# A change to a kernel

A Trainium2 kernel in Tile. Each change is traced through the code before it is run; then its result is given, and at the end why.

## The inputs

From the reference program:

~~~python
D_MODEL = 1024
BATCH = 1
SEQ = 256
DEPTH = 2
GRID_W = 64
CTX_LEN = 256
HEAD_DIM = D_MODEL // 16
FNET_GROUPS = 4
FNET_GROUP_DIM = D_MODEL // 8
FNET_WIDTH = FNET_GROUPS * FNET_GROUP_DIM
RET_HEADS = 4
RET_QK_DIM = HEAD_DIM
RET_V_DIM = 2 * HEAD_DIM
RET_CHUNK = 128
EVEN_SPLITS = (FNET_WIDTH,
               FNET_WIDTH + RET_HEADS * RET_QK_DIM,
               FNET_WIDTH + 2 * RET_HEADS * RET_QK_DIM,
               FNET_WIDTH + 2 * RET_HEADS * RET_QK_DIM + RET_HEADS * RET_V_DIM)
EVEN_IN_WIDTH = FNET_WIDTH + 2 * RET_HEADS * RET_QK_DIM + 2 * RET_HEADS * RET_V_DIM
EVEN_OUT_WIDTH = FNET_WIDTH + RET_HEADS * RET_V_DIM
DIFF_HEADS = 8
DIFF_V_DIM = 2 * HEAD_DIM
ODD_IN_WIDTH = 3 * DIFF_HEADS * 2 * HEAD_DIM
ODD_OUT_WIDTH = DIFF_HEADS * DIFF_V_DIM
Q_BLOCK = 128
ROPE_BASE = 10000.0
FFN_DIM = 256 * ((8 * D_MODEL // 3 + 255) // 256)
N_EXPERTS = 8
TOP_K = 2
EXPERT_DIM = 7 * D_MODEL // 2
N_MOD = 6
EPS = 1e-6
~~~

The reference program's inputs, by name, type and shape:

~~~text
x: float32 [1, 256, 1024]
c: float32 [1, 1024]
ctx: float32 [1, 256, 1024]
c_ctx: float32 [1024]
w_mod: float32 [2, 1024, 6144]
b_mod: float32 [2, 6144]
w_in_even: float32 [1, 1024, 2048]
w_out_even: float32 [1, 1024, 1024]
ret_decay_fwd: float32 [1, 4]
ret_decay_bwd: float32 [1, 4]
ffn_w1: float32 [1, 1024, 2816]
ffn_w3: float32 [1, 1024, 2816]
ffn_w2: float32 [1, 2816, 1024]
w_in_odd: float32 [1, 1024, 3072]
w_out_odd: float32 [1, 1024, 1024]
q_norm_gain: float32 [1, 64]
k_norm_gain: float32 [1, 64]
lambda_q1: float32 [1, 64]
lambda_k1: float32 [1, 64]
lambda_q2: float32 [1, 64]
lambda_k2: float32 [1, 64]
subln_gain: float32 [1, 128]
w_router: float32 [1, 1024, 8]
moe_w1: float32 [1, 8, 1024, 3584]
moe_w3: float32 [1, 8, 1024, 3584]
moe_w2: float32 [1, 8, 3584, 1024]
~~~

## The kernel

This version passes the check below. Parts that the changes do not touch are left out, as marked.

~~~python
import math
from collections import deque
from contextlib import ExitStack
import numpy as np
import concourse.bacc as bacc
import concourse.bass as bass
import concourse.tile as tile
from concourse import mybir
from concourse.bass_utils import run_bass_kernel_spmd
F32 = mybir.dt.float32
F32R = mybir.dt.float32r
U32 = mybir.dt.uint32
I32 = mybir.dt.int32
AF = mybir.ActivationFunctionType
ALU = mybir.AluOpType
AX = mybir.AxisListType
P = 128
D = 1024
KT = D // P
NC = 256
T = 512
FFN = 2816
NFT = FFN // P
EXP = 8
EDIM = 3584
NF = EDIM // 512
EPS = 1e-6
RAW, RAW0, RAWF, RAW2, RAW3, WS, WS2 = 4, 5, 3, 5, 5, 3, 1
MOE_S = 'V'
TURN = 7
FK = 7
KY = (2, 6)
QN = 4
PREP, GACT = 2, (0, 2)
TML = lambda V, G: [G, G, G, G]
LAM_INIT = 0.8 - 0.6 * float(np.exp(-0.3))
S_DEC, S_QG, S_QGS, S_KG, S_KGS, S_SUB, S_LAM, S_BMOD, S_C, S_WR, S_KC = np.cumsum(
    [0, 8, 64, 64, 64, 64, 1, 4, 96, 16, 64])
S_END = int(S_KC) + 1
C_ID, C_IO, C_TRI, C_RC, C_RS, C_R, C_END = np.cumsum([0, 128, 128, 128, 128, 128, 128])
def program(ctx, tc, a, out, upto=99, tap=None):
    nc = tc.nc
    global MOE
    V, S, G, TE = nc.vector, nc.scalar, nc.gpsimd, nc.tensor
    if tap is None:
        def tap(*_):
            pass
    def pool(name, bufs=1, **kw):
        return tc.tile_pool(name=name, bufs=bufs, **kw)
    MOE = [V if c == 'V' else G for c in MOE_S]
    ps = ctx.enter_context(pool("ps", 8, space=bass.MemoryType.PSUM))
    keep = ctx.enter_context(pool("keep"))
    rawp = ctx.enter_context(pool("raw", RAW))
    wsp = ctx.enter_context(pool("ws", WS))
    tmp = ctx.enter_context(pool("tmp", side="right"))
    early = ctx.enter_context(ExitStack())
    xs = [early.enter_context(pool("xc", side="right")).tile([P, KT, NC], F32, name="xc"),
          keep.tile([P, KT, NC], F32, name="xl")]
    def bank(name="ps"):
        return ps.tile([P, 512], F32, tag="ps", name=name)
    def t512(name):
        return tmp.tile([P, 512], F32, tag="t", name=name, bufs=6)
    def split(hi, lo, full, eng=None):
        S.copy(hi, full)
        (eng or V).tensor_tensor(lo, full, hi.bitcast(F32), op=ALU.subtract)
    def mm3(o, wh, wl, xh, xl, first, last, **kw):
        TE.matmul(o, wh, xh, start=first, stop=False, **kw)
        TE.matmul(o, wh, xl, start=False, stop=False, **kw)
        TE.matmul(o, wl, xh, start=False, stop=last, **kw)
    small = keep.tile([P, S_END], F32, name="small")
    nc.sync.dma_start(small, a["small"])
    const = keep.tile([P, int(C_RC)], F32, name="const")
    nc.scalar.dma_start(const, a["const"][:, :C_RC])
    sml = early.enter_context(pool("sml", side="right"))
    const2 = sml.tile([P, int(C_END - C_RC)], F32, name="const2")
# ... lines 76 to 79 left out
    ones = keep.tile([P, P], F32, name="ones")
    V.memset(ones, 1.0)
    ring, pairs, queue = [], [wsp] * WS, []
    def buffers(*pools):
        ring[:] = [p for p, n in pools for _ in range(n)]
    def load(src, parts=1):
        p = ring.pop(0)
        ring.append(p)
        t = p.tile([P, 2048], F32, tag="raw", name="raw")
        with tc.issue_after(queue[0].ins) if queue and queue[0] else ExitStack():
            for i in range(parts):
                c = slice(2048 // parts * i, 2048 // parts * (i + 1))
                d = nc.sync.dma_start(t[:, c], src[:, c])
        if queue:
            queue[0] = d
        return t
    class Stream:
        def __init__(self, ahead):
            self.todo, self.ready, self.split_, self.ahead, self.eng = deque(), deque(), deque(), ahead, [V]
            self.parts = 1
        def add(self, *srcs):
            self.todo.extend(srcs)
        def _more(self):
            src = self.todo.popleft()
            t = load(src, 1 if self.todo else self.parts)
            self.ready.extend((t, q) for q in range(2))
        def fetch(self, n=None):
            for _ in range(n or not self.ready):
                self._more()
        def prepare(self, n):
            while len(self.split_) < n and (self.ready or self.todo):
                self.fetch()
                t, q = self.ready.popleft()
                p = pairs.pop(0)
                pairs.append(p)
                hi = p.tile([P, 1024], F32R, tag="whi", name="whi")
                lo = p.tile([P, 1024], F32R, tag="wlo", name="wlo")
                self.eng.append(self.eng.pop(0))
                split(hi, lo, t[:, 1024 * q:1024 * (q + 1)], self.eng[-1])
                self.split_.append((hi, lo))
        def take(self, ahead=None):
            self.prepare(1 + (self.ahead if ahead is None else ahead))
            return self.split_.popleft()
    W = Stream(1)
    seq = [(e, f) for e in range(EXP) for f in range(NF)]
    def plan_experts():
        W.parts = 2
        for i, at in enumerate(seq + [None]):
            srcs = [a[n][at] for n in ("moe_w1", "moe_w3") if at]
            if i:
                srcs.append(a["moe_w2"][seq[i - 1]])
            W.add(*(b[:, 2048 * h:2048 * (h + 1)] for b in srcs for h in range(2)))
    silu_c = sml.tile([P, KT, 32], F32, name="silu_c")
    V.memset(silu_c, 0.0)
    S.activation(silu_c[:, :, 0:2], small[:, S_C:S_C + 16].rearrange("p (k s) -> p k s", s=2), AF.Silu)
    mods = [q.tile([P, 48, 2], F32, name=f"mods{l}") for l, q in enumerate((sml, keep))]
    def adaln(l, chunks):
        last = None
        def done(c, row):
            pt = bank("pt")
            for b in range(4):
                TE.transpose(pt[:, P * b:P * (b + 1)], row[:, P * b:P * (b + 1)], ident)
            red = tmp.tile([P, 4, 2], F32, tag="red", name="red", bufs=2)
            V.tensor_reduce(red, pt.rearrange("p (b j s) -> p b s j", b=4, j=4)[:, :, 0:2, :],
                            axis=AX.X, op=ALU.add)
            m = mods[l][:, 4 * c:4 * c + 4, :]
            bm = small[:, S_BMOD + 48 * l + 4 * c:S_BMOD + 48 * l + 4 * c + 4]
            V.tensor_tensor(m, red, bm.unsqueeze(2).to_broadcast([P, 4, 2]), op=ALU.add)
            if c // 2 in (1, 4):
                V.tensor_scalar_add(m, m, 1.0)
# ... lines 150 to 166 left out
    def adaln_first():
        for h in range(4):
# ... lines 169 to 180 left out
            red = tmp.tile([P, 4, 2], F32, tag="red", name="red", bufs=2)
# ... lines 182 to 189 left out
    def adaln_rows(l, blocks, sc, scr):
        for b in blocks:
            w = load(a["w_mod_t"][b])
            for i in range(2):
# ... lines 194 to 202 left out
                yield
    def run(steps, n=None):
        while n is None or n > 0:
            try:
                next(steps)
            except StopIteration:
                return
            if n is not None:
                n -= 1
    def mod(l, m, kt, s):
        return mods[l][:, 8 * m + kt, s:s + 1]
    def new_acc():
        return tmp.tile([P, T], F32, tag="acc", name="acc", bufs=1)
    def add_square(acc, kt, s, eng=V):
        c = slice(NC * s, NC * (s + 1))
        if kt == 0:
            S.activation(acc[:, c], xs[s][:, kt], AF.Square)
        else:
            sq = t512("sq")[:, :NC]
            S.activation(sq, xs[s][:, kt], AF.Square)
            eng.tensor_tensor(acc[:, c], acc[:, c], sq, op=ALU.add)
    def rsqrt(r, w, scale, src):
        h = tmp.tile([P, 8], F32, tag="rh", name="rh", bufs=2)[:, :w]
        V.tensor_scalar(h, src, 0.5 * scale, 0.5 * EPS, op0=ALU.mult, op1=ALU.add)
        yield
        yield from newton(r, w, h)
    def newton(r, w, h):
        g = tmp.tile([P, 8], F32, tag="rg", name="rg", bufs=2)[:, :w]
        V.tensor_scalar(r.bitcast(I32), h.bitcast(I32), -0.5, 1593268703.0 - 2.0 ** 31, op0=ALU.mult, op1=ALU.add)
        yield
        cols = [slice(i, i + 1) for i in range(w)] if w <= 2 else ()
        for _ in range(3):
            for c in cols:
                V.scalar_tensor_tensor(g[:, c], r[:, c], r[:, c], h[:, c], op0=ALU.mult, op1=ALU.mult)
            if not cols:
                V.tensor_mul(g, r, r)
                yield
                V.tensor_mul(g, g, h)
            yield
            for c in cols or (slice(0, w),):
                V.scalar_tensor_tensor(r[:, c], g[:, c], -1.5, r[:, c], op0=ALU.add, op1=ALU.mult)
            yield
    def rsqrt_act(r, w, scale, src):
        h = tmp.tile([P, 8], F32, tag="rh", name="rh", bufs=2)[:, :w]
        g = tmp.tile([P, 8], F32, tag="rg", name="rg", bufs=2)[:, :w]
        V.tensor_scalar(h, src, -0.5 * scale, -0.5 * EPS, op0=ALU.mult, op1=ALU.add)
        yield
        S.activation(g, h, AF.Ln, scale=-2.0)
        S.activation(r, g, AF.Exp, scale=-0.5)
        yield
        V.tensor_mul(g, r, r)
        yield
        V.tensor_mul(g, g, h)
        yield
        V.scalar_tensor_tensor(r, g, 1.5, r, op0=ALU.add, op1=ALU.mult)
        yield
    class Rstd:
        def __init__(self, src, n, cols, act=False):
            self.m, self.n, self.act = cols // P, n, act
            self.pt = bank("pt")
            for i in range(self.m):
                TE.matmul(self.pt[:, i:i + 1], src[:, P * i:P * (i + 1)], ones[:, 0:1], start=i == 0,
                          stop=i == self.m - 1, skip_group_check=True)
        def chain(self):
            m = self.m
            self.r = tmp.tile([P, 4], F32, tag="r4", name="r4", bufs=3)[:, :m]
            yield from (rsqrt_act if self.act else rsqrt)(self.r, m, 1.0 / self.n, self.pt[:, :m])
        def get(self):
            pr = bank("pr")[:, :P * self.m]
            for i in range(self.m):
                TE.matmul(pr[:, P * i:P * (i + 1)], self.r[:, i:i + 1].to_broadcast([P, P]), ident, start=i == 0,
                          stop=i == self.m - 1, skip_group_check=True)
            return pr
    def rstd_of(src, n, cols, act=False):
        r = Rstd(src, n, cols, act)
        run(r.chain())
        yield
        yield r.get()
    ends = {}
    def modulated(l, m, rstd, kts, kinds, hhi, hlo):
        for kt in kts:
            t = t512("nt")
            cs = [slice(NC * i, NC * (i + 1)) for i in range(len(kinds))]
            for c, s in zip(cs, kinds):
                V.scalar_tensor_tensor(t[:, c], xs[s][:, kt], mod(l, m + 1, kt, s), rstd[:, c],
                                       op0=ALU.mult, op1=ALU.mult)
                yield
            for c, s in zip(cs, kinds):
                shift = mod(l, m, kt, s)
                ends[S] = S.activation(hhi[:, kt, c], t[:, c], AF.Identity, bias=shift)
                ends[V] = V.scalar_tensor_tensor(hlo[:, kt, c], t[:, c], shift, hhi[:, kt, c].bitcast(F32),
                                                 op0=ALU.add, op1=ALU.subtract)
                yield
    def together(a, b):
        for _ in a:
            next(b, None)
        run(b)
    def normed_by(acc, n, cols, filler, n1, n2):
        run(filler, n1)
        steps = rstd_of(acc, n, cols)
        next(steps)
        run(filler, n2)
        return next(steps)
    def half_norms(l, m, acc, first=0):
        steps = rstd_of(acc[:, :NC], D, NC)
# ... lines 308 to 318 left out
    def residual(l, m, dt, po, acc, kinds=(0, 1), eng=V):
        for i, s in enumerate(kinds):
            V.scalar_tensor_tensor(xs[s][:, dt], po[:, NC * i:NC * (i + 1)], mod(l, m, dt, s), xs[s][:, dt],
                                   op0=ALU.mult, op1=ALU.add)
            if acc is not None:
                add_square(acc, dt, s, eng)
    def token_major(hhi, hlo, banks):
        banks.extend(bank("ptm") for _ in range(4))
        for q in range(4):
            wh, wl = W.take()
            for k2 in range(2):
# ... lines 330 to 336 left out
                yield
    def transposed(po, w, hh, hl, off=0):
        wh, wl = w
        for kt in range(KT):
            c = slice(off + P * kt, off + P * (kt + 1))
            mm3(po, wh[:, c], wl[:, c], hh(kt), hl(kt), kt == 0, kt == KT - 1)
# ... lines 343 to 366 left out
    hhi = act.tile([P, KT, T], F32R, tag="hhi", name="hhi")
    hlo = act.tile([P, KT, T], F32R, tag="hlo", name="hlo")
# ... lines 369 to 384 left out
    with ExitStack() as st:
        mix = st.enter_context(pool("mix"))
        qz = {n: mix.tile([P, 4, T], F32R, name=f"qz{n}") for n in "hl"}
        for n in "hl":
            G.memset(qz[n].bitcast(F32), 0.0)
        kT = {n: mix.tile([P, 2, T], F32R, name=f"kT{n}") for n in "hl"}
        yf = mix.tile([P, 4, T], F32, name="yf")
        fch = mix.tile([P, 1280], F32R, tag="ath", name="fch")
        fcl = mix.tile([P, 1280], F32R, tag="atl", name="fcl")
        uh = mix.tile([P, 4, 512], F32R, tag="tok", name="uh", bufs=2)
        ul = mix.tile([P, 4, 512], F32R, tag="tok", name="ul", bufs=2)
# ... lines 396 to 401 left out
        def four_a(gr):
            ah = mix.tile([P, 2, T], F32R, tag="fah", name="fah")
            al = mix.tile([P, 2, T], F32R, tag="fal", name="fal")
            for s in range(2):
                pa = bank("pa")
                for t2 in range(2):
                    d = slice(P * gr, P * (gr + 1))
                    n = slice(512 * t2, 512 * (t2 + 1))
                    mm3(pa, uh[:, 2 * s + t2, d], ul[:, 2 * s + t2, d], fch[:, n], fcl[:, n], t2 == 0, t2 == 1)
                pv = pa.rearrange("p (c n) -> p c n", c=2)
                split(ah[:, :, NC * s:NC * (s + 1)], al[:, :, NC * s:NC * (s + 1)], pv)
            return ah, al
        def four_b(gr, ah, al):
            py = bank("py")
            for c in range(2):
                m = slice(1024 + P * c, 1024 + P * (c + 1))
                mm3(py, fch[:, m], fcl[:, m], ah[:, c], al[:, c], c == 0, c == 1)
            S.copy(yf[:, gr], py)
# ... lines 420 to 430 left out
        lp = keep.tile([P, 2], F32, name="lp")
# ... lines 432 to 436 left out
        le = keep.tile([P, 2], F32, name="le")
        S.activation(le, pl[:, 0:2], AF.Exp)
        lam = keep.tile([P, 1], F32, name="lam")
# ... lines 440 to 442 left out
        sub = keep.tile([P, 1], F32, name="sub")
        V.tensor_scalar_mul(sub, small[:, S_SUB:S_SUB + 1], 1.0 - LAM_INIT)
        dec = small[:, S_DEC:S_DEC + 8]
        lg = mix.tile([P, 8], F32, name="lg")
        u = mix.tile([P, 8], F32, name="u")
        v2 = mix.tile([P, 8], F32, name="v2")
        w2 = mix.tile([P, 8], F32, name="w2")
        V.tensor_scalar_mul(u, dec, -1.0)
        V.tensor_tensor(u, u, dec, op=ALU.min)
# ... lines 452 to 463 left out
        masks = mix.tile([P, 4, 6, P], F32, name="masks")
        dist = mix.tile([P, 8, P], F32, tag="ath", name="dist")
# ... lines 466 to 471 left out
        for h in range(4):
            lf, lb = lg[:, h:h + 1], lg[:, 4 + h:5 + h]
            ex = mix.tile([P, 7, P], F32, tag="fah", name="ex")
# ... lines 475 to 490 left out
        tok = mix.tile([P, 4, 512], F32, tag="tok", name="qk", bufs=2)
# ... lines 492 to 530 left out
        vh = mix.tile([P, 4, 512], F32R, tag="tok", name="vh", bufs=2)
        vl = mix.tile([P, 4, 512], F32R, tag="tok", name="vl", bufs=2)
# ... lines 533 to 536 left out
        oms = [mix.tile([P, 2, T], F32, tag=f"fa{n}", name=f"om{n}") for n in "hl"]
# ... lines 538 to 541 left out
        def scores(h):
            ah = mix.tile([P, 1536], F32R, tag="ath", name="ah")
            al = mix.tile([P, 1536], F32R, tag="atl", name="al")
            for j, (c, i0) in enumerate(spans):
                n = T - i0
                pS = bank("pS")[:, :n]
                js = slice(P * j, P * (j + 1))
                mm3(pS, kT["h"][:, h // 2, js], kT["l"][:, h // 2, js],
                    qz["h"][:, h, i0:], qz["l"][:, h, i0:], True, True)
                t = t512("st")[:, :n]
                mk = masks[:, h].rearrange("p b i -> p (b i)")
                if j % 2 == 0:
                    V.tensor_mul(t, pS, mk[:, P:P + n])
                else:
                    V.tensor_mul(t[:, :NC], pS[:, :NC], mk[:, :NC])
                    if n > NC:
                        V.tensor_mul(t[:, NC:NC + P], pS[:, NC:NC + P], mk[:, 5 * P:6 * P])
                        V.tensor_mul(t[:, NC + P:], pS[:, NC + P:], mk[:, 3 * P:4 * P])
                split(ah[:, c], al[:, c], t)
            return ah, al
        def gate(h):
            pg = bank("pg")
            transposed(pg, W.take(), lambda k: hhi[:, k], lambda k: hlo[:, k])
            sg = t512("sg")
            S.activation(sg, pg, AF.Silu)
            return sg
# ... lines 568 to 591 left out
        mh = act.tile([P, KT, T], F32R, tag="hhi", name="mh")
        ml = act.tile([P, KT, T], F32R, tag="hlo", name="ml")
# ... lines 594 to 603 left out
        def first(kts):
            for kt in kts:
                c = slice(P * kt, P * (kt + 1))
                mm3(po, wh[:, c], wl[:, c], mh[:, kt], ml[:, kt], kt == 0, kt == KT - 1)
# ... lines 608 to 620 left out
    NG = NFT // 2
# ... lines 622 to 633 left out
    ws = [W.take() for _ in range(2)]
# ... lines 635 to 647 left out
    hhi = act.tile([P, KT, T], F32R, tag="hhi", name="hhi")
    hlo = act.tile([P, KT, T], F32R, tag="hlo", name="hlo")
# ... lines 650 to 654 left out
    sc = fs.tile([P, 2, D], F32, name="sc")
    nc.sync.dma_start(sc.rearrange("p s d -> p (s d)"), a["cc"].to_broadcast([P, 2 * D]))
    S.activation(sc, sc, AF.Silu)
    ad1v = adaln_rows(1, range(24), sc, fs.tile([P, D], F32, name="scr"))
    gg = []
    def ffn_hidden(ft):
        if ft >= NFT:
            return
        if ft % 2 == 0:
            gg.append(tuple(fp.tile([P, 2, T], F32R, tag=f"g{n}", name=f"g{n}") for n in "hl"))
# ... lines 665 to 707 left out
    ws = [W.take(3 - i) for i in range(4)]
    pairs.remove(wsf)
    for s in range(2):
        tk = slice(NC * s, NC * (s + 1))
        for dt in range(KT):
# ... lines 713 to 722 left out
            if s == 1 and dt == 6:
                hhi = act.tile([P, KT, T], F32R, tag="hhi", name="hhi")
                hlo = act.tile([P, KT, T], F32R, tag="hlo", name="hlo")
                norms.send((hhi, hlo))
    tap("x0b0", xs[0])
    tap("x0b1", xs[1])
    if upto <= 5:
        return
    sf.close()
    for g in range(4):
        W.add(*(a["w_in_odd"][i, g] for i in ((0, 1, 2) if g else (1, 0, 2))))
    W.add(*(a["w_out_odd"][g] for g in range(4)))
    with ExitStack() as st:
        at = st.enter_context(pool("att"))
        tabs = {}
        def tables():
          for nm, o in (("q", S_QG), ("k", S_KG)):
              t = at.tile([P, 2, 2, 64], F32, name=f"tab_{nm}")
              for i, (cc, g0) in enumerate(((rot_c, o), (rot_s, o + 64))):
                  V.tensor_tensor(t[:, i], cc.rearrange("p (t d) -> p t d", t=2),
                                  small[:, g0:g0 + 64].unsqueeze(1).to_broadcast([P, 2, 64]), op=ALU.mult)
              tabs[nm] = t
        oh = at.tile([P, KT, NC], F32R, name="oh")
        ol = at.tile([P, KT, NC], F32R, name="ol")
        def proj_halves(done):
            ws = [W.take(0)]
            with tc.issue_after(ends[S].ins):
                ws.append(W.take(0))
            for half in range(2):
                pb = bank("pp")
                for kt in range(KT):
                    wh, wl = ws[kt // 4]
                    c = slice(256 * (kt % 4), 256 * (kt % 4 + 1))
                    for i in range(2):
                        po = pb[:, 256 * i:256 * (i + 1)]
                        tk = slice(NC * half + P * i, NC * half + P * (i + 1))
                        kw = dict(skip_group_check=True)
                        TE.matmul(po, hhi[:, kt, tk], wh[:, c], start=kt == 0 and i == 0, stop=False, **kw)
                        TE.matmul(po, hhi[:, kt, tk], wl[:, c], start=False, stop=False, **kw)
                        TE.matmul(po, hlo[:, kt, tk], wh[:, c], start=False, stop=kt == KT - 1 and i == 1, **kw)
                    if half == 0 and kt in KY:
                        yield
                if half == 0:
                    first = pb
            done(0, first)
            done(1, pb)
            yield
        def proj(tiles, done):
            banks = [bank("pp") for _ in range(len(tiles) // 2)]
            for q in range(2):
                wh, wl = W.take()
                for k4 in range(4):
                    kt = 4 * q + k4
                    c = slice(256 * k4, 256 * (k4 + 1))
                    for i, tt in enumerate(tiles):
                        po = banks[i // 2][:, 256 * (i % 2):256 * (i % 2 + 1)]
                        tk = slice(P * tt, P * (tt + 1))
                        f, e = kt == 0 and i % 2 == 0, kt == KT - 1 and i % 2 == 1
                        kw = dict(skip_group_check=True)
                        TE.matmul(po, hhi[:, kt, tk], wh[:, c], start=f, stop=False, **kw)
                        TE.matmul(po, hhi[:, kt, tk], wl[:, c], start=False, stop=False, **kw)
                        TE.matmul(po, hlo[:, kt, tk], wh[:, c], start=False, stop=e, **kw)
                    yield
            for i, po in enumerate(banks):
                done(tiles[2 * i] // 2, po)
        def normed(nm, half, po):
            sq = t512("sq")
            S.activation(sq, po, AF.Square)
            r = t512("r")
            rv = r.rearrange("p (h d) -> p h d", d=64)
            x = po
            if half:
                t = t512("rt")
                p4, r4, t4 = (z.rearrange("p (t h d) -> p t h d", t=2, d=64) for z in (po, r, t))
                tab = tabs[nm]
                V.tensor_tensor(r4, p4, tab[:, 0].unsqueeze(2).to_broadcast([P, 2, 4, 64]), op=ALU.mult)
                for hf in range(2):
                    d, o = slice(32 * hf, 32 * hf + 32), slice(32 - 32 * hf, 64 - 32 * hf)
                    V.tensor_tensor(t4[:, :, :, d], p4[:, :, :, o],
                                    tab[:, 1, :, d].unsqueeze(2).to_broadcast([P, 2, 4, 32]), op=ALU.mult)
                V.tensor_add(r, r, t)
                x = r
            ss = tmp.tile([P, 8], F32, tag="ss", name="ss", bufs=3)
            V.tensor_reduce(ss, sq.rearrange("p (h d) -> p h d", d=64), axis=AX.X, op=ALU.add)
            run(rsqrt_act(ss, 8, 1.0 / 64, ss))
            V.tensor_tensor(rv, x.rearrange("p (h d) -> p h d", d=64), ss.unsqueeze(2).to_broadcast([P, 8, 64]),
                            op=ALU.mult)
            return r
        def heads(r):
            pt = bank("pt")
            for h in range(2):
                for i in range(2):
                    TE.transpose(pt[:, P * (2 * h + i):P * (2 * h + i + 1)],
                                 r[:, 256 * i + P * h:256 * i + P * (h + 1)], ident)
            return pt.rearrange("p (h t) -> p h t", h=2)
        class Group:
            def __init__(self, g):
                self.kT = {n: at.tile([P, 2, T], F32R, tag=f"kT{n}", name=f"kT{n}", bufs=2) for n in "hl"}
                self.v = {n: at.tile([P, 4, 256], F32R, tag=f"v{n}", name=f"v{n}", bufs=2) for n in "hl"}
                self.qT = {n: at.tile([P, 2, NC], F32R, tag=f"qT{n}", name=f"qT{n}", bufs=2) for n in "hl"}
                self.r = {}
                self.q = proj(range(2, 4), lambda half, po: self.norm("q", half, po))
                norm_k = lambda half, po: self.norm("k", half, po)
                self.k = proj(range(4), norm_k) if g else proj_halves(norm_k)
                self.vs = proj(range(4), self.values)
            def norm(self, nm, half, po):
                self.r[nm, half] = normed(nm, half, po)
            def values(self, half, po):
                pv = po.rearrange("p (t c) -> p t c", t=2)
                split(self.v["h"][:, 2 * half:2 * half + 2], self.v["l"][:, 2 * half:2 * half + 2], pv)
            def keys(self, half):
                pt = heads(self.r["k", half])
                tk = slice(NC * half, NC * (half + 1))
                kh, kl = (self.kT[n][:, :, tk] for n in "hl")
                if half:
                    split(kh, kl, pt)
                else:
                    kc = small[:, S_KC:S_KC + 1]
                    S.mul(kh, pt, kc)
                    V.scalar_tensor_tensor(kl, pt, kc, kh.bitcast(F32), op0=ALU.mult, op1=ALU.subtract)
            def queries(self):
                pt = heads(self.r["q", 1])
                S.mul(self.qT["h"], pt, 0.125)
                V.scalar_tensor_tensor(self.qT["l"], pt, 0.125, self.qT["h"].bitcast(F32),
                                       op0=ALU.mult, op1=ALU.subtract)
        class Attend:
            def __init__(self, g, grp):
                self.g, self.grp, self.probs = g, grp, {}
                self.aT = [None, None]
                self.po = None
            def scores(self, h, qt):
                es, rs_ = [], []
                qT, kT = self.grp.qT, self.grp.kT
                qs = slice(P * qt, P * (qt + 1))
                pS = [bank("pS") for _ in range(2)]
                for i, (x, y) in enumerate(("hh", "hl", "lh")):
                    for m in range(2):
                        rows = slice(64 * m, 64 * m + 64)
                        TE.matmul(pS[m], qT[x][rows, h, qs], kT[y][rows, h], start=i == 0, stop=i == 2)
                for m in range(2):
                    mx = tmp.tile([P, 1], F32, tag="mx", name="mx", bufs=4)
                    V.tensor_reduce(mx, pS[m], axis=AX.X, op=ALU.max, negate=True)
                    ex = t512("ex")
                    sm = tmp.tile([P, 1], F32, tag="sm", name="sm", bufs=4)
                    S.activation(ex, pS[m], AF.Exp, bias=mx, accum_out=sm)
                    V.reciprocal(sm, sm)
                    es.append(ex)
                    rs_.append(sm)
                V.tensor_mul(rs_[1], rs_[1], lam)
                S.mul(es[1], es[1], rs_[1])
                V.scalar_tensor_tensor(es[0], es[0], rs_[0], es[1], op0=ALU.mult, op1=ALU.subtract)
                self.probs[h, qt] = es[0]
            def turn(self, h, qt):
                if qt == 0:
                    self.aT[h] = {n: at.tile([P, 4, NC], F32R, tag=f"aT{n}", name=f"aT{n}", bufs=2) for n in "hl"}
                pt = bank("pt")
                for kt in range(4):
                    TE.transpose(pt[:, P * kt:P * (kt + 1)], self.probs[h, qt][:, P * kt:P * (kt + 1)], ident)
                qs = slice(P * qt, P * (qt + 1))
                split(self.aT[h]["h"][:, :, qs], self.aT[h]["l"][:, :, qs], pt.rearrange("p (k q) -> p k q", k=4))
            def mix(self, h):
                if h == 0:
                    self.po = bank("po")
                e = slice(P * h, P * (h + 1))
                v, aT = self.grp.v, self.aT[h]
                for kt in range(4):
                    mm3(self.po[:, NC * h:NC * (h + 1)], v["h"][:, kt, e], v["l"][:, kt, e],
                        aT["h"][:, kt], aT["l"][:, kt], kt == 0, kt == 3)
            def finish(self, hs=(0, 1)):
                c = slice(NC * hs[0], NC * (hs[-1] + 1))
                n = NC * len(hs)
                sq = t512("sq")[:, :n]
                S.activation(sq, self.po[:, c], AF.Square)
                t = t512("ot")[:, :n]
                S.mul(t, self.po[:, c], sub)
                yield
                steps = rstd_of(sq, P, n, True)
                next(steps)
                yield
                V.tensor_mul(t, t, next(steps))
                c = slice(2 * self.g + hs[0], 2 * self.g + hs[-1] + 1)
                tv = t.rearrange("p (h t) -> p h t", t=NC)
                split(oh[:, c], ol[:, c], tv)
                yield
        def out_proj(g):
            for q in range(2):
                wh, wl = W.take()
                for dt in range(4 * q, 4 * q + 4):
                    for j in range(2):
                        part(2 * g + j, dt, wh, wl)
                yield
        def part(h, dt, wh, wl):
            c = slice(512 * (h % 2) + P * (dt % 4), 512 * (h % 2) + P * (dt % 4 + 1))
            po = pos[dt // 2][:, NC * (dt % 2):NC * (dt % 2 + 1)]
            f, e = h == 0 and dt % 2 == 0, h == KT - 1 and dt % 2 == 1
            kw = dict(skip_group_check=True)
            TE.matmul(po, wh[:, c], oh[:, h], start=f, stop=False, **kw)
            TE.matmul(po, wh[:, c], ol[:, h], start=False, stop=False, **kw)
            TE.matmul(po, wl[:, c], oh[:, h], start=False, stop=e, **kw)
        def after(n, f):
            with tc.issue_after(ends[n].ins):
                f()
        W.eng = [V]
        grp = Group(0)
        run(grp.k, 1)
        run(norms, 1)
        after(S, lambda: W.prepare(1))
        run(grp.k, 1)
        run(norms)
        after(V, tables)
        run(grp.k)
        run(grp.q)
        wr = small[:, S_WR:S_WR + 64].rearrange("p (k e) -> p k e", e=EXP)
        sw = t512("sw")[:, :KT * EXP].rearrange("p (k e) -> p k e", e=EXP)
        V.tensor_tensor(sw, wr, mods[1][:, 8 * 3:8 * 4, 1:2].to_broadcast([P, KT, EXP]), op=ALU.mult)
        sr = t512("sr")[:, :EXP]
        V.tensor_reduce(sr, sw.rearrange("p k e -> p e k"), axis=AX.X, op=ALU.add)
        ps_ = bank("ps")
        TE.matmul(ps_[:, 0:EXP], ones, sr, start=True, stop=True)
        V.tensor_tensor(wr, wr, mods[1][:, 8 * 4:8 * 5, 1:2].to_broadcast([P, KT, EXP]), op=ALU.mult)
        cst = keep.tile([P, EXP], F32, name="cst")
        V.tensor_copy(cst, ps_[:, 0:EXP])
        fin = iter(())
        for g in range(4):
            at_ = Attend(g, grp)
            v = grp.vs
            run(v, 4)
            grp.keys(0)
            grp.queries()
            grp.keys(1)
            run(v, 1)
            at_.scores(0, 0)
            run(fin)
            run(v, 1)
            at_.scores(0, 1)
            run(v)
            if g == 3:
                break
            nx = grp = Group(g + 1)
            q, k = nx.q, nx.k
            at_.turn(0, 0)
            at_.scores(1, 0)
            run(q, 4)
            at_.turn(0, 1)
            at_.scores(1, 1)
            run(q)
            at_.mix(0)
            at_.turn(1, 0)
            run(k, 2)
            at_.turn(1, 1)
            run(k, 1)
            at_.mix(1)
            fin = at_.finish()
            run(fin, 1)
            run(k, 4)
            run(fin, 1)
            run(k)
        early.close()
        raw2 = ctx.enter_context(pool("raw2", RAW2, side="right", reuse_waits="tile"))
        W.fetch(len(W.todo))
        buffers((raw2, RAW2), (rawp, RAW))
# ... lines 984 to 986 left out
        W.fetch(1)
        o = (z for g in range(3) for z in out_proj(g))
        pos = [bank("po") for _ in range(4)]
        at_.turn(0, 0)
        at_.scores(1, 0)
        run(o, 1)
        at_.turn(0, 1)
        at_.scores(1, 1)
        at_.mix(0)
        fin = at_.finish((0,))
        run(fin, 1)
        run(o, 1)
        at_.turn(1, 0)
        run(o, 1)
        run(fin)
        at_.turn(1, 1)
        run(o, 1)
        at_.mix(1)
        fin = at_.finish((1,))
        run(fin, 1)
        run(o)
        run(fin, 1)
        ws = [W.take(0) for _ in range(2)]
        W.eng = [G]
        W.prepare(PREP)
        xT = {}
        def sums(dt):
            for tt in range(2):
                x_ = xs[1][:, dt, P * tt:P * (tt + 1)]
                TE.matmul(pl[:, 8 * tt:8 * (tt + 1)], x_, wr[:, dt], start=dt == tt == 0, stop=dt == KT - 1 and tt == 1,
                          skip_group_check=True)
        def turned(dt):
            if dt % 4 == 0:
                for tt in range(2):
                    xT[tt, dt // 4] = bank("xT")
            for tt in range(2):
                m = TE.transpose(xT[tt, dt // 4][:, P * (dt % 4):P * (dt % 4 + 1)], xs[1][:, dt, P * tt:P * (tt + 1)],
                                 ident)
            return m
# ... lines 1026 to 1029 left out
        sqs = keep.tile([P, 3, 2], F32, name="sqs")
        hh = keep.tile([P, 2], F32, name="hh")
        cuts = (0, 4, 8)
        def squares(i):
            d, e = cuts[i:i + 2]
            c = slice(P * (d % 4), P * ((e - 1) % 4 + 1))
            for tt in range(2):
                sq = t512("sq")
                m = S.activation(sq[:, c], xT[tt, d // 4][:, c], AF.Square, accum_out=sqs[:, i, tt:tt + 1])
            if i:
                V.scalar_tensor_tensor(hh, sqs[:, i], 0.5 / D, hh, op0=ALU.mult, op1=ALU.add)
            else:
                V.tensor_scalar(hh, sqs[:, 0], 0.5 / D, 0.5 * EPS, op0=ALU.mult, op1=ALU.add)
            return m
# ... lines 1044 to 1074 left out
    rstd = mo.tile([P, 2], F32, name="rstd")
    run(newton(rstd, 2, hh))
    lg2 = mo.tile([P, 2, EXP], F32, name="lg2")
# ... lines 1078 to 1082 left out
    m8 = mo.tile([P, 2, 8], F32, name="m8")
    ix = mo.tile([P, 2, 8], U32, name="ix")
    fx = mo.tile([P, 2, 8], F32, name="fx")
# ... lines 1086 to 1089 left out
    ohs = [mo.tile([P, 2, EXP], F32, name=f"oh{i}") for i in range(2)]
    sel = mo.tile([P, 2, EXP], F32, name="sel")
# ... lines 1092 to 1100 left out
    rk = mo.tile([P, 2, EXP], F32, name="rk")
    V.scalar_tensor_tensor(rk, pk[:, 0:16].rearrange("p (t e) -> p t e", t=2), 1.0, sel, op0=ALU.add, op1=ALU.mult)
    hot = mo.tile([P, 2, 2, P], F32R, name="hot")
    def one_hots(p2):
        for tt in range(2):
            for i in range(2):
                V.tensor_scalar(hot[:, tt, i], io, rk[:, tt, 2 * p2 + i:2 * p2 + i + 1], None, op0=ALU.is_equal)
    one_hots(0)
    tm = {n: mo.tile([P, 2, D], F32R, name=f"tm{n}") for n in "hl"}
# ... lines 1110 to 1118 left out
    comb = mo.tile([P, 2, EXP], F32, name="comb")
    most_i = mo.tile([P, 1], I32, name="most_i")
    def gates():
        g2 = mo.tile([P, 2, 2], F32, name="g2")
# ... lines 1123 to 1134 left out
        mc = mo.tile([P, 1], F32, name="mc")
        V.tensor_reduce(mc, pc[:, 0:8], axis=AX.X, op=ALU.max)
        V.tensor_copy(most_i, mc)
    pT = mo.tile([P, 2, NC], F32R, name="pT")
    gs = mo.tile([P, EXP], F32, name="gs")
    def slots_back(p2):
        pt = bank("pt")
        for i in range(4):
            TE.transpose(pt[:, P * i:P * (i + 1)], hot[:, i % 2, i // 2].bitcast(F32), ident)
        S.copy(pT, pt.rearrange("p (e t) -> p e t", e=2))
        pg = bank("pg")
        for e in range(2):
            for tt in range(2):
                TE.matmul(pg[:, e:e + 1], hot[:, tt, e].bitcast(F32), comb[:, tt, 2 * p2 + e:2 * p2 + e + 1],
                          start=tt == 0, stop=tt == 1)
        V.tensor_copy(gs[:, 2 * p2:2 * p2 + 2], pg[:, 0:2])
    ep = ctx.enter_context(pool("exp"))
    def part_of(pg, d2, n):
        for i in range(2):
            dt = 2 * d2 + i
            for tt in range(2):
                TE.matmul(pg[:, NC * i:NC * (i + 1)], tm[n][:, tt, P * dt:P * (dt + 1)],
                          hot[:, tt].rearrange("p e s -> p (e s)"), start=n == "h" and tt == i == 0,
                          stop=n == "l" and tt == i == 1, skip_group_check=True)
    def gather(p2, first=False):
        res = {n: ep.tile([P, KT, 2 * P], F32R, tag=f"x{n}", name=f"x{n}") for n in "hl"}
# ... lines 1161 to 1183 left out
    def experts(x0, then=None):
        xg, py, gTs = {}, {}, {}
        def hidden(po, e):
# ... lines 1187 to 1198 left out
            return ms
        def turn(i, sl, m=None):
            pt = bank("pt")
            with tc.issue_after(getattr(m, "ins", m)) if m else ExitStack():
                for k in range(4):
                    TE.transpose(pt[:, P * k:P * (k + 1)], sl[:, P * k:P * (k + 1)], ident)
            gT = {n: t512(f"g{n}").bitcast(F32R).rearrange("p (k s) -> p k s", k=4) for n in "hl"}
            split(gT["h"], gT["l"], pt.rearrange("p (k s) -> p k s", k=4))
            gTs[i] = gT
        def finish(i):
            e, f = seq[i]
            if f == 0:
                py[e] = [bank("py") for _ in range(2)]
            gT = gTs.pop(i)
            for ft in range(4):
                wh, wl = W.take()
                first, last = f == 0 and ft == 0, f == NF - 1 and ft == 3
                for n in range(2):
                    for g, w in (("h", wh), ("h", wl), ("l", wh)):
                        TE.matmul(py[e][n], gT[g][:, ft], w[:, 512 * n:512 * (n + 1)], start=first and g == "h" and w is wh,
                                  stop=last and g == "l")
        def rows(e):
            ys = []
            for n in range(2):
                yh, yl = (t512(f"y{z}").bitcast(F32R) for z in "hl")
                S.mul(yh, py[e][n], gs[:, e:e + 1])
                V.scalar_tensor_tensor(yl, py[e][n], gs[:, e:e + 1], yh.bitcast(F32), op0=ALU.mult, op1=ALU.subtract)
                ys.append((yh, yl))
            return ys
        def scatter(e, ys):
            for dt in range(KT):
                po = bank("po")[:, :NC]
                yh, yl = ys[dt // 4]
                c = slice(P * (dt % 4), P * (dt % 4 + 1))
                TE.matmul(po, yh[:, c], pT[:, e % 2], start=True, stop=False)
                TE.matmul(po, yl[:, c], pT[:, e % 2], start=False, stop=True)
                residual(1, 5, dt, po, None, (1,))
                if e == EXP - 1 and dt % 2:
                    nc.sync.dma_start(out[:, NC * (dt - 1):NC * (dt + 1)],
                                      xs[1][:, dt - 1:dt + 1].rearrange("p k t -> p (k t)"))
# ... lines 1239 to 1300 left out
def lay_out(inputs):
    g = {k: np.asarray(v) for k, v in inputs.items()}
    def cont(v):
        return np.ascontiguousarray(v)
    def kmajor(w, halves=2):
        n = w.shape[1] // 512
        k = KT // halves
        return cont(w.reshape(halves, k, P, n, 512).transpose(3, 0, 2, 1, 4)).reshape(n, halves, P, k * 512)
    def cmajor(w):
        n = w.shape[1] // 256
        return cont(w.reshape(KT, P, n, 2, P).transpose(2, 1, 3, 0, 4)).reshape(n, P, 2048)
# ... lines 1312 to 1322 left out
    s[:, S_KC] = np.tile(g["k_norm_gain"][0], 2)
# ... lines 1324 to 1347 left out
def kernel(**inputs):
    arrays = lay_out(inputs)
    nc = bacc.Bacc("TRN2", target_bir_lowering=False, num_devices=1)
    a = {n: nc.dram_tensor(n, v.shape, F32, kind="ExternalInput").ap() for n, v in arrays.items()}
    out = nc.dram_tensor("out", (P, KT * NC), F32, kind="ExternalOutput").ap()
    with tile.TileContext(nc) as tc, ExitStack() as ctx:
        program(ctx, tc, a, out)
    r = run_bass_kernel_spmd(nc, [arrays], core_ids=[0])
    y = np.asarray(r.results[0]["out"]).reshape(P, KT, NC)
    return np.ascontiguousarray(y.transpose(2, 1, 0)).reshape(1, NC, D)
~~~

## The check

Each version is built for the chip and then run in the instruction-level simulator with its race detector on. The run must end, and the outputs must be finite and agree with the reference within bounds. A version can fail by a data race, a semaphore race, a deadlock, NaN or inf, wrong values, a read of memory that it has not written, or a refusal by the build. The simulator fills memory that was never written with NaN and refuses most reads of bytes that still belong to an earlier tile. Tile gives a tile its slot at its first write; tiles of one tag take their slots in the order in which the code first writes them, while other ready work may be reordered; a deadlock over slots is found when the kernel is built.

## Change 1, to the kernel above

~~~diff
--- before.py
+++ after.py
@@ -242,39 +242,25 @@
             for c in cols or (slice(0, w),):
                 V.scalar_tensor_tensor(r[:, c], g[:, c], -1.5, r[:, c], op0=ALU.add, op1=ALU.mult)
             yield
-    def rsqrt_act(r, w, scale, src):
-        h = tmp.tile([P, 8], F32, tag="rh", name="rh", bufs=2)[:, :w]
-        g = tmp.tile([P, 8], F32, tag="rg", name="rg", bufs=2)[:, :w]
-        V.tensor_scalar(h, src, -0.5 * scale, -0.5 * EPS, op0=ALU.mult, op1=ALU.add)
-        yield
-        S.activation(g, h, AF.Ln, scale=-2.0)
-        S.activation(r, g, AF.Exp, scale=-0.5)
-        yield
-        V.tensor_mul(g, r, r)
-        yield
-        V.tensor_mul(g, g, h)
-        yield
-        V.scalar_tensor_tensor(r, g, 1.5, r, op0=ALU.add, op1=ALU.mult)
-        yield
     class Rstd:
-        def __init__(self, src, n, cols, act=False):
-            self.m, self.n, self.act = cols // P, n, act
+        def __init__(self, src, n, cols):
+            self.m, self.n = cols // P, n
             self.pt = bank("pt")
             for i in range(self.m):
                 TE.matmul(self.pt[:, i:i + 1], src[:, P * i:P * (i + 1)], ones[:, 0:1], start=i == 0,
                           stop=i == self.m - 1, skip_group_check=True)
         def chain(self):
             m = self.m
-            self.r = tmp.tile([P, 4], F32, tag="r4", name="r4", bufs=3)[:, :m]
-            yield from (rsqrt_act if self.act else rsqrt)(self.r, m, 1.0 / self.n, self.pt[:, :m])
+            self.r = tmp.tile([P, 4], F32, tag="r4", name="r4", bufs=2)[:, :m]
+            yield from rsqrt(self.r, m, 1.0 / self.n, self.pt[:, :m])
         def get(self):
             pr = bank("pr")[:, :P * self.m]
             for i in range(self.m):
                 TE.matmul(pr[:, P * i:P * (i + 1)], self.r[:, i:i + 1].to_broadcast([P, P]), ident, start=i == 0,
                           stop=i == self.m - 1, skip_group_check=True)
             return pr
-    def rstd_of(src, n, cols, act=False):
-        r = Rstd(src, n, cols, act)
+    def rstd_of(src, n, cols):
+        r = Rstd(src, n, cols)
         run(r.chain())
         yield
         yield r.get()
@@ -742,6 +728,7 @@
                   V.tensor_tensor(t[:, i], cc.rearrange("p (t d) -> p t d", t=2),
                                   small[:, g0:g0 + 64].unsqueeze(1).to_broadcast([P, 2, 64]), op=ALU.mult)
               tabs[nm] = t
+        qzs = [{n: at.tile([P, 2, 2, NC], F32R, name=f"qz{n}{i}") for n in "hl"} for i in range(2)]
         oh = at.tile([P, KT, NC], F32R, name="oh")
         ol = at.tile([P, KT, NC], F32R, name="ol")
         def proj_halves(done):
@@ -804,7 +791,7 @@
                 x = r
             ss = tmp.tile([P, 8], F32, tag="ss", name="ss", bufs=3)
             V.tensor_reduce(ss, sq.rearrange("p (h d) -> p h d", d=64), axis=AX.X, op=ALU.add)
-            run(rsqrt_act(ss, 8, 1.0 / 64, ss))
+            run(rsqrt(ss, 8, 1.0 / 64, ss))
             V.tensor_tensor(rv, x.rearrange("p (h d) -> p h d", d=64), ss.unsqueeze(2).to_broadcast([P, 8, 64]),
                             op=ALU.mult)
             return r
@@ -819,7 +806,7 @@
             def __init__(self, g):
                 self.kT = {n: at.tile([P, 2, T], F32R, tag=f"kT{n}", name=f"kT{n}", bufs=2) for n in "hl"}
                 self.v = {n: at.tile([P, 4, 256], F32R, tag=f"v{n}", name=f"v{n}", bufs=2) for n in "hl"}
-                self.qT = {n: at.tile([P, 2, NC], F32R, tag=f"qT{n}", name=f"qT{n}", bufs=2) for n in "hl"}
+                self.qz = qzs[g % 2]
                 self.r = {}
                 self.q = proj(range(2, 4), lambda half, po: self.norm("q", half, po))
                 norm_k = lambda half, po: self.norm("k", half, po)
@@ -842,9 +829,13 @@
                     V.scalar_tensor_tensor(kl, pt, kc, kh.bitcast(F32), op0=ALU.mult, op1=ALU.subtract)
             def queries(self):
                 pt = heads(self.r["q", 1])
-                S.mul(self.qT["h"], pt, 0.125)
-                V.scalar_tensor_tensor(self.qT["l"], pt, 0.125, self.qT["h"].bitcast(F32),
-                                       op0=ALU.mult, op1=ALU.subtract)
+                for m in range(2):
+                    rows = slice(64 * m, 64 * m + 64)
+                    hi = self.qz["h"][rows, :, m]
+                    S.mul(hi, pt[rows], 0.125)
+                    V.scalar_tensor_tensor(self.qz["l"][rows, :, m], pt[rows], 0.125, hi.bitcast(F32),
+                                           op0=ALU.mult, op1=ALU.subtract)
+        exs = deque(range(4))
         class Attend:
             def __init__(self, g, grp):
                 self.g, self.grp, self.probs = g, grp, {}
@@ -852,19 +843,20 @@
                 self.po = None
             def scores(self, h, qt):
                 es, rs_ = [], []
-                qT, kT = self.grp.qT, self.grp.kT
+                qz, kT = self.grp.qz, self.grp.kT
                 qs = slice(P * qt, P * (qt + 1))
-                pS = [bank("pS") for _ in range(2)]
-                for i, (x, y) in enumerate(("hh", "hl", "lh")):
-                    for m in range(2):
-                        rows = slice(64 * m, 64 * m + 64)
-                        TE.matmul(pS[m], qT[x][rows, h, qs], kT[y][rows, h], start=i == 0, stop=i == 2)
                 for m in range(2):
+                    pS = bank("pS")
+                    mm3(pS, qz["h"][:, h, m, qs], qz["l"][:, h, m, qs], kT["h"][:, h], kT["l"][:, h], True, True)
                     mx = tmp.tile([P, 1], F32, tag="mx", name="mx", bufs=4)
-                    V.tensor_reduce(mx, pS[m], axis=AX.X, op=ALU.max, negate=True)
-                    ex = t512("ex")
+                    V.tensor_reduce(mx, pS, axis=AX.X, op=ALU.max, negate=True)
+                    if self.g < 3 and m == 0:
+                        exs.rotate(1)
+                        ex = xs[0][:, 2 * exs[0]:2 * exs[0] + 2].rearrange("p k t -> p (k t)")
+                    else:
+                        ex = t512("ex")
                     sm = tmp.tile([P, 1], F32, tag="sm", name="sm", bufs=4)
-                    S.activation(ex, pS[m], AF.Exp, bias=mx, accum_out=sm)
+                    S.activation(ex, pS, AF.Exp, bias=mx, accum_out=sm)
                     V.reciprocal(sm, sm)
                     es.append(ex)
                     rs_.append(sm)
@@ -896,7 +888,7 @@
                 t = t512("ot")[:, :n]
                 S.mul(t, self.po[:, c], sub)
                 yield
-                steps = rstd_of(sq, P, n, True)
+                steps = rstd_of(sq, P, n)
                 next(steps)
                 yield
                 V.tensor_mul(t, t, next(steps))
@@ -930,18 +922,12 @@
         run(grp.k, 1)
         run(norms)
         after(V, tables)
+        with tc.issue_after(ends[V].ins):
+            for z in qzs:
+                for n in "hl":
+                    G.memset(z[n].bitcast(F32), 0.0)
         run(grp.k)
         run(grp.q)
-        wr = small[:, S_WR:S_WR + 64].rearrange("p (k e) -> p k e", e=EXP)
-        sw = t512("sw")[:, :KT * EXP].rearrange("p (k e) -> p k e", e=EXP)
-        V.tensor_tensor(sw, wr, mods[1][:, 8 * 3:8 * 4, 1:2].to_broadcast([P, KT, EXP]), op=ALU.mult)
-        sr = t512("sr")[:, :EXP]
-        V.tensor_reduce(sr, sw.rearrange("p k e -> p e k"), axis=AX.X, op=ALU.add)
-        ps_ = bank("ps")
-        TE.matmul(ps_[:, 0:EXP], ones, sr, start=True, stop=True)
-        V.tensor_tensor(wr, wr, mods[1][:, 8 * 4:8 * 5, 1:2].to_broadcast([P, KT, EXP]), op=ALU.mult)
-        cst = keep.tile([P, EXP], F32, name="cst")
-        V.tensor_copy(cst, ps_[:, 0:EXP])
         fin = iter(())
         for g in range(4):
             at_ = Attend(g, grp)
@@ -952,31 +938,41 @@
             grp.keys(1)
             run(v, 1)
             at_.scores(0, 0)
+            run(v, 1)
             run(fin)
-            run(v, 1)
             at_.scores(0, 1)
             run(v)
             if g == 3:
                 break
             nx = grp = Group(g + 1)
             q, k = nx.q, nx.k
+            at_.scores(1, 0)
+            run(q, 3)
             at_.turn(0, 0)
-            at_.scores(1, 0)
-            run(q, 4)
-            at_.turn(0, 1)
             at_.scores(1, 1)
             run(q)
+            at_.turn(0, 1)
             at_.mix(0)
+            run(k, 2)
             at_.turn(1, 0)
-            run(k, 2)
+            run(k, 1)
             at_.turn(1, 1)
             run(k, 1)
             at_.mix(1)
             fin = at_.finish()
             run(fin, 1)
-            run(k, 4)
-            run(fin, 1)
             run(k)
+            if g == 0:
+                wr = small[:, S_WR:S_WR + 64].rearrange("p (k e) -> p k e", e=EXP)
+                sw = t512("sw")[:, :KT * EXP].rearrange("p (k e) -> p k e", e=EXP)
+                V.tensor_tensor(sw, wr, mods[1][:, 8 * 3:8 * 4, 1:2].to_broadcast([P, KT, EXP]), op=ALU.mult)
+                sr = t512("sr")[:, :EXP]
+                V.tensor_reduce(sr, sw.rearrange("p k e -> p e k"), axis=AX.X, op=ALU.add)
+                ps_ = bank("ps")
+                TE.matmul(ps_[:, 0:EXP], ones, sr, start=True, stop=True)
+                V.tensor_tensor(wr, wr, mods[1][:, 8 * 4:8 * 5, 1:2].to_broadcast([P, KT, EXP]), op=ALU.mult)
+                cst = keep.tile([P, EXP], F32, name="cst")
+                V.tensor_copy(cst, ps_[:, 0:EXP])
         early.close()
         raw2 = ctx.enter_context(pool("raw2", RAW2, side="right", reuse_waits="tile"))
         W.fetch(len(W.todo))
@@ -987,12 +983,12 @@
         W.fetch(1)
         o = (z for g in range(3) for z in out_proj(g))
         pos = [bank("po") for _ in range(4)]
-        at_.turn(0, 0)
         at_.scores(1, 0)
         run(o, 1)
+        at_.turn(0, 0)
         at_.turn(0, 1)
+        at_.mix(0)
         at_.scores(1, 1)
-        at_.mix(0)
         fin = at_.finish((0,))
         run(fin, 1)
         run(o, 1)
~~~

### Trace

1. The hunks, in order.
- `rsqrt_act` is removed. `Rstd` and `rstd_of` lose `act`, and tag `r4` goes from 3 buffers to 2.
- `qzs` is added to pool `att`: four tiles of [P, 2, 2, 256] F32R.
- `normed` uses `rsqrt` on `ss` with width 8.
- `Group` drops tag `qT` and takes `qzs[g % 2]`. `queries` writes rows 0-63 for m = 0 and rows 64-127 for m = 1.
- `exs` is added. `scores` takes one bank per m, contracts all 128 rows, and for g < 3, m = 0 puts `ex` in `xs[0]`.
- `finish` calls `rstd_of` without `True`.
- `G.memset` of the four `qz` tiles is added after `tables`. The `wr/sw/sr/ps_/cst` block leaves this place.
- The loop over g is reordered: one `run(fin, 1)` goes, `run(k, 4)` goes, and the `sw` block now stands after `run(k)` when g == 0.
- The g = 3 tail delays `turn(0, 0)` and puts `mix(0)` before `scores(1, 1)`.

2. `rsqrt` on width 8. `h` is written from `src` before `newton` writes `r`, so `ss` as both is safe. With w = 8, `cols` is empty, so `g = r*r`, `g = g*h`, `r = (g - 1.5)*r`. The start value is negative (the constant has `- 2.0 ** 31`), each trip flips the sign, and three trips give a positive result. `h` carries `0.5*scale*src + 0.5*EPS`, which is the right half argument. For `r4` at 2 buffers, each `Rstd.r` is read by its `get()` before the second following chain starts in the printed attention code, so at most two overlap.

3. `qz` contents. Who writes rows 64-127 of the m = 0 plane? `G.memset(z[n].bitcast(F32), 0.0)` covers all four tiles before the first `queries`, and `queries` never touches the opposite rows: `self.qz["h"][rows, :, m]`. The shapes are [64, 2, 256] on both sides, with start partitions 0 and 64. GpSimd writes SBUF only. The stationary operand is [128, 128] and the moving one `kT["h"][:, h]` is [128, 512], so the output is one bank. The other head half is multiplied by zero. Group g + 2 rewrites the same `qzs` tile after the matmuls of g, as a tracked write after read.

4. Space: `qT` held 2 × 2 × 2 KiB = 8 KiB per partition and `qzs` holds 4 × 4 KiB = 16 KiB. Growth is 8 KiB and the pool sizes are partly left out, so no total can be formed.

5. `xs[0]` as scratch. Context rows are last read by `modulated` through `norms`, finished by `run(norms)` before the loop. `exs` rotates 3, 2, 1, 0, so the slices start at k = 6, 4, 2, 0, each [P, 512] F32. Group 0 makes four `scores` calls and uses all four. Group 1 reuses k = 6 for (0, 0) after `turn(0, 0)` of group 0, a tracked order. At g = 3, `self.g < 3` is false, so nothing touches `xs[0]` after `early.close()`. `tap` does nothing by default.

6. The tail at g = 3: the held `probs` are (0,0), (0,1), (1,0), three tag `t` slots, and `scores(1, 0)` adds one passing `ex`. Four of 6 is fine. `scores(1, 1)` comes after both turns of head 0.

7. Now the loop over g and tag `t` (`t512`, bufs=6). `finish` runs up to its first yield: `sq = t512("sq")`, `t = t512("ot")`. Their readers come later: `sq` by the matmuls in `Rstd.__init__`, `t` by `V.tensor_mul(t, t, next(steps))`. The old code had a second `run(fin, 1)` before the last `run(k)`, which issued the `Rstd` matmuls and let `sq` go. The new code has a single `run(fin, 1)`, and the rest waits for `run(fin)` in the next trip.

8. Trip g = 0, live tag `t` tiles after `run(fin, 1)`: r of (q,1), finish `sq`, `ot`, which is 3. `run(k)` then does the last trips of `proj` and both `done` calls. Half 0 adds its `sq` and r(k,0); its `sq` goes after the reduce, leaving 4. Half 1 adds `sq` (5), r(k,1) (6) and `rt` (a seventh). Does `rt` block? The reader of that `sq` is `V.tensor_reduce(ss, ...)`, which needs only `sq` and an `ss` slot of 3. It is ready and may be reordered ahead, so the slot is freed for `rt`, and `rt` ends with `V.tensor_add(r, r, t)`. Live after `run(k)`: r(q,1), r(k,0), r(k,1), finish `sq`, `ot` = 5.

9. Next comes the moved block, g == 0. `sw = t512("sw")` takes slot 6 of 6. `sr = t512("sr")` is first written by `V.tensor_reduce(sr, sw...)` and is the seventh. Can any of the six be freed first?
- `sw`: its only reader is the reduce that writes `sr`, so it is held.
- r(q,1), r(k,0), r(k,1): read by `heads` in the next trip, whose transposes first write a `bank("pt")`.
- finish `sq`: read by the `Rstd` matmuls, which first write another `bank("pt")`, in the next trip.
- `ot`: read by the multiply with `pr`, a bank written later still.

10. Could those later bank writes be reordered ahead, as the reduce was in step 8? All banks share tag `ps`, and tiles of one tag are first written in code order. `ps_ = bank("ps")` stands before all of them, and its first write is `TE.matmul(ps_[:, 0:EXP], ones, sr, start=True, stop=True)`, which needs `sr`. So `sr` waits for a slot, `sw` is held until the reduce that writes `sr`, every other release waits for a later bank, and every later bank waits for `ps_`, which waits for `sr`. The cycle is closed and does not depend on the schedule.

11. Recheck of the count against the old place of the block: there `sw` and `sr` came before the loop, after `run(grp.q)`, with r(k,0), r(k,1), r(q,1) live, 5 in all with both. In the new place finish `sq` and `ot` are added, 7 in all. Only g == 0 has the block; trips 1 and 2 end at 5 live and continue, since the next `heads` banks need no new `t` tile.

12. Weighing: steps 2, 3, 5 and 6 leave no wrong value or unwritten read. The space of step 4 stays open. The certain fault is the slot cycle of steps 9 and 10, between the 6 slots of tag `t` and the order of tag `ps`. The forecast is that the build reports a deadlock while scheduling the first trip of the attention loop.

Verdict before the run: it deadlocks (chance of passing: 4 in 100).

### Result

The version deadlocked.

~~~text
DeadlockException: Deadlock detected!
Tile raw_6561 (needed by I-6562, InstDMACopy from kernel.py::92) is waiting for a slot of tag 'raw' (without tag= or offset=, a tile's tag is its name) of pool 'raw' (bufs=4); all of that tag's slots are held by raw_5797, raw_6012, raw_6172, raw_6346.
Tile whi_5953 (needed by I-5955, InstTensorCopy from kernel.py::64) is waiting for a slot of tag 'whi' (without tag= or offset=, a tile's tag is its name) of pool 'ws' (bufs=3); all of that tag's slots are held by whi_5616, whi_5722, whi_5799.
Tile sr_5713 (needed by I-5714, InstTensorReduce from kernel.py::970) is waiting for a slot of tag 't' of pool 'tmp' (bufs=6); all of that tag's slots are held by ot_5612, r_5486, r_5670, r_5689, sq_5610, sw_5711.
If the tiles on a line above must be live at the same time, raise bufs= for their tag or give some of them another tag.
  line 1349, in kernel: with tile.TileContext(nc) as tc, ExitStack() as ctx:
~~~

## Trying a fix

Steps 9 and 10 found it: `sr_5713` is the seventh tile of tag `t`, behind `sw_5711`, `r_5486`, `r_5670`, `r_5689`, `sq_5610` and `ot_5612`. The `raw` and `whi` lines follow from that stall. `sr` has EXP = 8 columns, so tag `ss` fits it.

~~~diff
--- before.py
+++ after.py
@@ -967,5 +967,5 @@
                 sw = t512("sw")[:, :KT * EXP].rearrange("p (k e) -> p k e", e=EXP)
                 V.tensor_tensor(sw, wr, mods[1][:, 8 * 3:8 * 4, 1:2].to_broadcast([P, KT, EXP]), op=ALU.mult)
-                sr = t512("sr")[:, :EXP]
+                sr = tmp.tile([P, EXP], F32, tag="ss", name="sr", bufs=3)
                 V.tensor_reduce(sr, sw.rearrange("p k e -> p e k"), axis=AX.X, op=ALU.add)
                 ps_ = bank("ps")
~~~

Every earlier `ss` tile is released by the multiply in its own `normed`, which needs no later bank, so `sr` gets a slot, `ps_` is written and the cycle opens. `sw` remains the sixth `t` tile and leaves with its reduce. The `ss` slots keep their size and number, so no space is added. The risk left is a fault hidden so far, such as a later slot wait. Chance of passing: 83 in 100.

The patched version passed the check.

The patched version passed, so the build, the check's values and race detection accept `sr` in tag `ss`; no chip ran it. The patch cures the fault for the check: `ps_` can be written without a seventh `t` slot. The moved block stays, and nothing of the change is undone. A later `normed` may wait for the slot that `sr` holds.

## Why change 1 failed

Tiles of one tag are first written in code order, which the check states. A slot wait is therefore hopeless when the tile that waits feeds the first write of a bank, and every holder is freed only by the write that waits for the slot, as `sw` is by the reduce into `sr`, or behind a later bank of that tag. Before the change the block stood after `run(grp.q)`, before any `finish` had started: three `r`, `sw` and `sr` made 5 of the 6 slots.

On a chip. The build stops while the instructions are being ordered, so no program exists and nothing reaches a chip.

The trace in hindsight. The forecast was right, and by the real cause. Steps 8 to 10 decided it: the six holders named in step 9 are those in the message, and step 10 supplies the edge that the message does not print, the `ps` order through `ps_`. Step 4 left the space of `qzs` open on left-out pool sizes; the patched version keeps `qzs` and builds, which settles that 8 KiB growth. Its pass also supports, in the simulator, the `rsqrt` of step 2, the zeroed `qz` rows of step 3, the `exs` scratch use of step 5 and the tail of step 6, all of which it keeps.

To carry over. When a block that takes temporaries is moved, count the held slots of the shared tag at its new place, with those of any generator left half run. If none is free, look for a holder that can be released without the waiting write. A release does not help if it needs a tile, such as a PSUM bank, whose first write code order puts after a tile of the same tag that the waiting write feeds.
